# A change to a kernel

A Trainium2 kernel in Tile. Each change is traced through the code before it is run; then its result is given, and at the end why.

## The reference

~~~python
import numpy as np
def setup_inputs():
    m, k, n = 4096, 4096, 4096
    return {
        "a": np.random.randn(m, k).astype(np.float32),
        "b": np.random.randn(k, n).astype(np.float32),
        "alpha": np.float32(0.01),
    }
def reference(a: np.ndarray, b: np.ndarray, alpha: np.float32) -> np.ndarray:
    x = np.matmul(a, b)
    return np.where(x > 0, x, alpha * x)
import numpy as _np_drawn
_drawn = setup_inputs
def setup_inputs():
    _np_drawn.random.seed(242238721)
    return _drawn()
~~~

## The kernel

This version passes the check below. Parts that the changes do not touch are left out, as marked.

~~~python
from contextlib import ExitStack
import concourse.bass as bass
import concourse.tile as tile
from concourse import mybir
from concourse._compat import with_exitstack
from concourse.masks import make_identity
P = 128
DT = mybir.dt.float16
BF16 = mybir.dt.bfloat16
FP32 = mybir.dt.float32
U32 = mybir.dt.uint32
SQUARE = mybir.ActivationFunctionType.Square
I32 = mybir.dt.int32
ADD = mybir.AluOpType.add
SUB = mybir.AluOpType.subtract
MULT = mybir.AluOpType.mult
MAX = mybir.AluOpType.max
MIN = mybir.AluOpType.min
LE = mybir.AluOpType.is_le
GE = mybir.AluOpType.is_ge
X = mybir.AxisListType.X
XY = mybir.AxisListType.XY
KC = 8
KW = KC * P
KU = 4
RUNS = [2, 1]
NT = 512
MT = 4
RM = MT * P
TURNS = [[0], [0, 1], [1, 2, 3], [2, 3]]
CACHED = 2
LAST = 1
OTHERS = (0, 3)
KEPT_T = {CACHED: 1, 0: 2, 3: 2}
KEPT_IN = {(LAST, 0): 0, (LAST, 1): 0, (0, 0): 0, (0, 1): 0, (3, 0): 1, (3, 1): 0}
LATE = (1, 3)
EVEN = 4.0
GREATEST = 1e7
LEAST = 1.0
# ... lines 40 to 47 left out
):
    nc = tc.nc
    M, K = a.shape
# ... lines 51 to 53 left out
    G = M // (2 * RM)
    J = N // (2 * NT)
    small_pool = ctx.enter_context(tc.tile_pool(name="small", bufs=1))
    a_pool = ctx.enter_context(tc.tile_pool(name="ablk", bufs=2))
    x_pool = ctx.enter_context(tc.tile_pool(name="x", bufs=3))
    b_pool = ctx.enter_context(tc.tile_pool(name="bblk", bufs=2))
    a16_pool = ctx.enter_context(tc.tile_pool(name="a16", bufs=3))
    c_pool = ctx.enter_context(tc.tile_pool(name="c", bufs=2))
    dram_pool = ctx.enter_context(tc.tile_pool(name="kept", bufs=1, space=bass.MemoryType.DRAM))
    psum_pool = ctx.enter_context(tc.tile_pool(name="psum", bufs=1, space=bass.MemoryType.PSUM))
    ident = small_pool.tile([P, P], DT, name="ident")
    make_identity(nc, ident)
    ctx.enter_context(tc.manual_schedule())
    w = small_pool.tile([P, NT], DT, name="w")
    nc.vector.memset(w, 0.0)
    x = small_pool.tile([P, 8], FP32, name="x")
    nc.vector.memset(x, 0.0)
    b_two = [x_pool.tile([P, KC // 2, 2 * NT], FP32, name="b_in", tag="x") for _ in range(2)]
    b_in = [b_two[c // 4][:, c % 4, :] for c in range(KC)]
    a_in = x_pool.tile([P, MT, KW], FP32, name="a_in", tag="x")
# ... lines 74 to 81 left out
    wp = psum_pool.tile([P, NT], FP32, name="wp", tag="ps3")
    for _ in range(11):
        nc.tensor.matmul(wp, w[:, :P], w, start=True, stop=True)
    at = {}
    bt = {}
    def new_a(g, h, u):
        if (g, h, u) not in at:
            tag = f"a{h + 1}{u // 2 + 1}"
            at[g, h, u] = a_pool.tile([P, KC // 2, RM, 2], DT, name=tag, tag=tag)
        return at[g, h, u]
    def new_b(j, u, nt):
        if (j, u, nt) not in bt:
            tag = f"b{u // 2 + 1}{nt + 1}"
            bt[j, u, nt] = b_pool.tile([P, KC, NT], DT, name=tag, tag=tag)
        return bt[j, u, nt]
    def load_a(row, k0, kw, tiles, to, dt=DT):
        kc = kw // P
        held = []
        def fetch():
            a16 = a16_pool.tile([P, 4 * tiles, kw // 4], dt, name="a16")
            for q in range(4):
                src = a[row:row + tiles * P, k0 + q * kw // 4:k0 + (q + 1) * kw // 4]
                nc.gpsimd.dma_start(a16[32 * q:32 * q + 32], src.rearrange("(g i) w -> i g w", i=32))
            held.append(a16)
        def turn(t0=0, t1=tiles):
            parts = to(t0, t1)
            n = kc // 2 // len(parts)
            src = (held[0][:, 4 * t0:4 * t1, :].rearrange("p g w -> p (g w)").bitcast(U32)
                   .rearrange("p (g j c) -> p g c j", j=32, c=kc // 2))
            for i, part in enumerate(parts):
                nc.vector.transpose(
                    part.rearrange("p c m e -> p c (m e)").bitcast(U32)
                    .rearrange("p c (g i) -> p g c i", i=32),
                    src[:, :, i * n:(i + 1) * n, :],
                )
        turn.held = held
# ... lines 118 to 121 left out
        tiles = 2 * RUNS[u]
        kw = KW // RUNS[u]
        def piece(mt, tiles, r):
            def to(t0, t1):
                rows = slice((mt + t0) * P, (mt + t1) * P)
                return [new_a(g, h, u)[:, r * kw // P // 2:(r + 1) * kw // P // 2, rows, :]]
            row = ((g * 2 + h) * MT + mt) * P
            return load_a(row, u * KW + r * kw, kw, tiles, to)
# ... lines 130 to 133 left out
    def whole_half(g, h, mt, half):
        def to(t0, t1):
            rows = slice((mt + t0) * P, (mt + t1) * P)
            return [new_a(g, h, 2 * half + k)[:, :, rows, :] for k in range(2)]
        return load_a(((g * 2 + h) * MT + mt) * P, half * 2 * KW, 2 * KW, 1, to)
    def rows_of(mat, u, c, wide, whole):
        if u >= 2 or whole:
            per = 2 * KC
            k0 = u // 2 * 2 * KW
            c += u % 2 * KC
        else:
            per = KC // RUNS[u]
            k0 = u * KW + c // per * per * P
        return mat[k0:k0 + per * P, :].rearrange("(p c) n -> p c n", p=P)[:, c % per:c % per + wide, :]
    def b_rows(j, u, c, wide, nt=None, whole=False):
        n0 = j * 2 * NT + (nt or 0) * NT
        return rows_of(b[:, n0:n0 + (2 * NT if nt is None else NT)], u, c, wide, whole)
    def load_b(j, u, c, wide, nt):
        nc.gpsimd.dma_start(new_b(j, u, nt)[:, c:c + wide, :], b_rows(j, u, c, wide, nt))
    def place(g, h, mt, j, nt):
        row = ((g * 2 + h) * MT + mt) * P
        col = (j * 2 + nt) * NT
        return out[row:row + P, col:col + NT]
    def places(g, h, mt, j, nt):
        row = ((g * 2 + h) * MT + mt) * P
        col = (j * 2 + nt) * NT
        return out[row:row + 2 * P, col:col + NT].rearrange("(m p) n -> p m n", p=P)
    def a_cols(t, c, mt):
        return t[:, c // 2, mt * P:(mt + 1) * P, c % 2]
    def new_bank(i):
        return psum_pool.tile([P, NT], FP32, name="ps", tag=f"ps{i}")
    stats = small_pool.tile([P, 3, 2, 16], FP32, name="stats")
# ... lines 166 to 168 left out
    class Measure:
        def __init__(self, which, parts, pairs, room=None):
            self.which, self.parts, self.pairs, self.room = which, parts, pairs, room
            self.held = []
        def place(self, n):
            if self.room is not None:
                return self.room[n] if isinstance(self.room, list) else self.room[:, n]
            return a16_pool.tile([P, 2048], BF16, name="sq", tag="a16")
        def square(self, n):
            to = self.place(n)
            nc.scalar.activation(to, self.parts[n], SQUARE)
            self.held.append(to)
        def begin(self):
            for n in range(3):
                self.square(n)
        def parts_of_end(self):
            total, *more = self.held[:3]
            nc.vector.tensor_add(total, total, more[0])
            if len(self.held) == 3:
                self.square(3)
            yield
            nc.vector.tensor_add(total, total, more[1])
            yield
            nc.vector.tensor_add(total, total, self.held[3])
            yield
            fold(self.which, total, self.place(2), self.pairs)
            yield
        def end(self):
            for _ in self.parts_of_end():
                pass
    class MeasureInTwo(Measure):
        def begin(self):
            for n in range(2):
                self.square(n)
        def parts_of_end(self):
            total, more = self.held
            for n in (2, 3, None):
                nc.vector.tensor_add(total, total, more)
                if n is not None:
                    nc.scalar.activation(more, self.parts[n], SQUARE)
                yield
            fold(self.which, total, more, self.pairs)
            yield
    def fold(which, total, turned, pairs, weight=1.0):
# ... lines 213 to 218 left out
        r = small_pool.tile([P, 16], FP32, name="r")
# ... lines 220 to 229 left out
    def halves(t):
        t = t.rearrange("p x y -> p (x y)") if len(t.shape) == 3 else t.rearrange("p c m e -> p (c m e)")
        return [t[:, :2048], t[:, 2048:]]
    def mm(ps, h, u, mt, nt, c, first, last):
        nc.tensor.matmul(
            ps, a_cols(at[0, h, u], c, mt), bt[0, u, nt][:, c, :],
            start=first, stop=last,
        )
# ... lines 238 to 260 left out
    def leaky(t):
        nc.vector.scalar_tensor_tensor(t, t, alpha, t, op0=MULT, op1=MAX if alpha <= 1 else MIN)
    def spill(t, h, mt, banks):
        for nt in range(2):
            kept = part[h][:, mt, nt * NT:(nt + 1) * NT]
            if t == 0:
                if nt:
                    nc.vector.tensor_copy(kept, banks[mt, nt])
                else:
                    nc.scalar.copy(kept, banks[mt, nt])
            else:
                nc.vector.tensor_add(kept, banks[mt, nt], kept)
    def leave_first(h, mt):
        kept = part[h][:, mt, :]
        leaky(kept)
        row = (h * MT + mt) * P
        nc.sync.dma_start(out[row:row + P, :2 * NT], kept)
    runs = RUNS[0]
    rw = per * P
    a_rounded = a_pool.tile([P, MT, KW], DT, name="a_rounded", tag="a22")
# ... lines 281 to 294 left out
    def round_a(i, r, tiles):
        k = slice(r * rw, (r + 1) * rw)
        nc.vector.tensor_copy(a_rounded[:, i:i + tiles, k], a_in[:, i:i + tiles, k])
    def turn_a(i, r, tiles):
# ... lines 299 to 302 left out
        else:
            tag = "ps7" if r else f"ps{4 + i}"
            turned = psum_pool.tile([P, per, 2 if r else 1, P], DT, name="turned", tag=tag)
# ... lines 306 to 319 left out
    def round_b(i):
        for nt, copy in ((0, nc.scalar.copy), (1, nc.vector.tensor_copy)):
            copy(new_b(0, 0, nt)[:, i, :], b_in[i][:, nt * NT:(nt + 1) * NT])
    there = {"a": [], "b": []}
    waiting = []
# ... lines 325 to 327 left out
    def mm0(mt, c, nt, stop=False):
        if (mt, nt) == (MT - 1, 1) and not open_bank["late"]:
            late.append(c)
            return
        started = (mt, nt) in banks
        if not started:
            banks[mt, nt] = new_bank(2 * mt + nt)
        mm(banks[mt, nt], 0, 0, mt, nt, c, not started, stop)
    def work(keep=0):
        now = waiting[:len(waiting) - keep]
        del waiting[:len(now)]
        for nt in range(2):
            for mt, c in now:
                mm0(mt, c, nt)
    def ahead(n):
        return next(m for m in range(len(order) - n) if order[n + 1 + m][0] == "b")
    round_a(*order[1][1:])
    for n, (what, i, *more) in enumerate(order):
# ... lines 346 to 366 left out
    room = x_pool.tile([P, 4, KC // 2 * RM], DT, name="room", tag="x")
    part[0] = x_pool.tile([P, MT, 2 * NT], FP32, name="part", tag="x")
# ... lines 369 to 382 left out
    c_rooms = [c_pool.tile([P, 2048], BF16, name="sq", tag=f"c{n % 2}") for n in range(4)]
# ... lines 384 to 386 left out
    junk = small_pool.tile([P, NT], BF16, name="junk")
    rows_made = []
    first_rows = {}
    def square_rows(piece, n, to):
        for q in range(4):
            nc.scalar.activation(junk, piece[:, q, :], SQUARE, accum_out=to[:, 4 * n + q:4 * n + q + 1])
    def square_first(h, n):
        if (h, n) in first_rows:
            return
        if h not in first_rows:
            first_rows[h] = small_pool.tile([P, 16], FP32, name="rows", tag=f"rows{h}")
        first_rows[h, n] = True
        square_rows(turns[4 + 2 * h][n].held[0], n, first_rows[h])
        if n == MT - 1:
            rows_made.append(first_rows[h])
    HALF = NT // 2
    QUARTER = KC * HALF
    last_turn = len(TURNS[-1])
    t_of_b21 = {n: room[:, n - 1] for n in range(1, 5)}
    def quarters_of_first(nt):
        return {(k, n): bt[0, 2 + k, nt][:, :, n * HALF:(n + 1) * HALF] for k in range(2) for n in range(2)}
    for i in range(1, len(steps) - last_turn):
# ... lines 409 to 427 left out
        if first:
            banks = {(mt, nt): new_bank(2 * mt + nt) for mt in range(MT) for nt in range(2)}
            if h not in part:
                part[h] = x_pool.tile([P, MT, 2 * NT], FP32, name="part", tag="x")
# ... lines 432 to 446 left out
        if i == 3:
            one, other = first_columns
            one.begin()
            ends_of_one, ends_of_other = one.parts_of_end(), other.parts_of_end()
            next(ends_of_one)
            other.begin()
            for _ in ends_of_one:
                pass
            next(ends_of_other)
            square_first(0, MT - 1)
        if i == 4:
# ... lines 458 to 464 left out
    kept = dram_pool.tile([2, KU * KW, NT], DT, name="kept")
    kept_t = {(name, j): dram_pool.tile([2, P, KC * NT], DT, name=f"kept_{name}_{j}")
              for name in ("t3", "t2") for j in KEPT_T}
    kept_half = {j: dram_pool.tile([2, 2, P, KC * NT], DT, name=f"kept_half{j}") for j in (LAST, *OTHERS)}
    regions = [(0, j) for j in range(1, J)]
    regions += [(g, j) for g in range(1, G) for j in ([2, 0, 3, 1] if g < G - 1 else [2, 0, 1, 3])]
    def fetch_b(i, quads, ks):
        if i >= len(regions):
            return
        for half, nt in quads:
            for k in ks:
                fetch_unit(i, 2 * half + k, nt)
    def keep_half_unread(j):
        for nt in range(2):
            for k in range(2):
                to = kept_half[j][k, nt].rearrange("p (c n) -> p c n", n=NT)
                for c in range(0, KC, 4):
                    nc.gpsimd.dma_start(to[:, c:c + 4, :], b_rows(j, 2 + k, c, 4, nt))
    def move_t(name, j, t, k, out, queue=nc.sync):
        ends = kept_t[name, j][k], t.rearrange("p c n -> p (c n)")
        queue.dma_start(*(ends if out else ends[::-1]))
    def fetch_unit(i, u, nt, later=False):
        g, j = regions[i]
        half = u // 2
        t = b_pool.tile([P, KC, NT], DT, name="b", tag=f"b{half + 1}{nt + 1}")
# ... lines 490 to 508 left out
    def a_sum(to, x0, x1, op):
        f = lambda t: t.rearrange("p c m e -> p (c m e)")
        nc.vector.tensor_tensor(f(to), f(x0), f(x1), op)
    def new_s(g, name):
        t = whole_s[g, name] = x_pool.tile([P, 2, KC // 2, RM, 2], DT, name=name, tag="x")
        for k in range(2):
            s[g, name, k] = t[:, k]
        return t
# ... lines 517 to 530 left out
    def operand(g, name, k):
        if name[0] == "s":
            return s[g, name, k]
        return at[g, int(name[1]) - 1, 2 * (int(name[2]) - 1) + k]
    def b_sum(to, x0, x1, op):
        f = lambda t: t.rearrange("p c n -> p (c n)")
        nc.vector.tensor_tensor(f(to), f(x0), f(x1), op)
    def measure(i, which, x, y, kind=Measure, at_hand=True):
        if which:
            tiles = [have_b[i, 2 * x + k, y] for k in (ks if at_hand else (0, 1))]
        else:
            tiles = [at[regions[i][0], x, 2 * y + k] for k in range(2)]
        parts = halves(tiles[0]) + halves(tiles[1])
        return kind(which, parts, not which)
    def note_rows(but=0):
        while len(rows_made) > but:
            r = rows_made.pop(0)
            for n, op in enumerate((MAX, MIN, ADD)):
                nc.vector.tensor_tensor(stats[:, n, 0], stats[:, n, 0], r, op)
    def judge(line):
        ends = small_pool.tile([P, 3, 2], FP32, name="ends")
        for n, op in enumerate((MAX, MIN, ADD)):
            nc.vector.tensor_reduce(ends[:, n], stats[:, n], axis=X, op=op)
        lines = dram_pool.tile([P, 6], FP32, name="lines")
# ... lines 555 to 557 left out
        by = line.rearrange("o (p n w) -> o n w p", n=3, w=2)
        most, least, total, ok, more = (
            small_pool.tile([1, 2], FP32, name=name) for name in ("most", "least", "total", "ok", "more"))
# ... lines 561 to 567 left out
        good = small_pool.tile([1, 1], I32, name="good")
# ... lines 569 to 572 left out
    EARLY = {
        (0, 2): [A11], (0, 3): [B11], (1, 0): [B21], (1, 1): [B11], (2, 3): [B21], (2, 1): [B12], (3, 1): [B21],
    }
    IN_C = (3, 0)
    MEASURED = {
# ... lines 578 to 580 left out
    PRODUCTS = [("a11", 0, 0), ("a12", 1, 0), ("s2", 0, 0), ("s3", 0, 1), ("s1", 0, 0), ("a22", 1, 0), ("s4", 1, 1)]
    kept_s2 = dram_pool.tile([2, P, KC * RM], DT, name="kept_s2")
    kept_q = {name: dram_pool.tile([4, P, QUARTER], DT, name=f"kept_q{name}") for name in ("a22", "s4", "s1")}
    made = dram_pool.tile([2, NT], DT, name="made")
    FIRST = {LATE, (2, 0), (2, 3), (3, 0), (3, 1), (3, 3)}
    kept_s3 = dram_pool.tile([P, QUARTER], DT, name="kept_s3")
    kept_x21 = {name: dram_pool.tile([P, QUARTER], DT, name=f"kept_x{name}") for name in ("a22", "s4")}
    side = 0
    def a_quarter(t):
        return t.rearrange("p (c m e) -> p c m e", m=HALF, e=2)
    def b_quarter(t):
        return t.rearrange("p (c n) -> p c n", n=HALF)
    def quarters_of_b(i, half, nt):
        return {(k, n): have_b[i, 2 * half + k, nt][:, :, n * HALF:(n + 1) * HALF]
                for k in range(2) for n in range(2)}
    def quarters_of_a(g, name):
        return {(h, k): operand(g, name, k)[:, :, h * HALF:(h + 1) * HALF, :] for h in range(2) for k in range(2)}
    def t3_of_b(y):
        nc.vector.tensor_tensor(y[0, 1], y[1, 1], y[0, 1], SUB)
    def sums_of_b(y, to, some=(2, 4, 1)):
        tt = nc.vector.tensor_tensor
        f = lambda n: b_quarter(to[n])
        if 2 in some:
            tt(f(2), y[0, 1], y[0, 0], ADD)
        if 4 in some:
            tt(f(4), y[1, 0], f(2), SUB)
        if 1 in some:
            tt(f(1), y[1, 1], f(2), SUB)
# ... lines 609 to 611 left out
        def make(n, x0, x1, op):
            if n not in some:
                return
            made[n] = room(n)
            f = lambda t: made[t].rearrange("p (c m) -> p c m", m=2 * HALF) if isinstance(t, int) else x[t]
            nc.vector.tensor_tensor(f(n), f(x0), f(x1), op)
            if g:
                nc.sync.dma_start(kept_q[name][n - 1], made[n])
# ... lines 620 to 625 left out
    def x21(g, name):
        return operand(g, name, 0)[:, :, HALF:, :]
    def by_chunk(t):
        return t.rearrange("p c m e -> p c (m e)") if len(t.shape) == 4 else t.rearrange("p (c m) -> p c m", m=2 * HALF)
    def keep_x21(g, name):
        if g < G - 1:
            nc.sync.dma_start(by_chunk(kept_x21[name]), by_chunk(x21(g, name)))
    def load_x21(g, name):
        if g:
            for c in range(KC // 2):
                nc.sync.dma_start(by_chunk(x21(g, name))[:, c], by_chunk(kept_x21[name])[:, c])
    def sums_of_s3(g, some, room=None):
        x = {key: by_chunk(q) for key, q in quarters_of_a(g, "s3").items()}
        rooms = s3_rooms(g)
        sx = {n: by_chunk(room) for n, room in rooms.items()}
        for n in some:
            if n == 4:
                sx[4] = by_chunk(room)
            x0, x1, op = {1: (x[1, 0], x[1, 1], ADD), 2: (sx[1], x[0, 0], SUB),
                          3: (x[0, 0], x[1, 0], SUB), 4: (x[0, 1], sx[2], SUB)}[n]
            nc.vector.tensor_tensor(sx[n], x0, x1, op)
            if n == 4:
                nc.sync.dma_start(kept_s3, room)
    def s3_rooms(g):
        return {1: x21(g, "a22"), 2: x21(g, "s4"), 3: x21(g, "s3")}
    def load_sums(name, to, which, queue=nc.sync):
        for n in which:
            queue.dma_start(to[n], kept_q[name][n - 1])
    def quarter_product(xq, yq, to, first=False, by_row=False, banks=1):
        order = [(c, m) for c in range(KC) for m in range(2)]
        if by_row:
            order = [(c, m) for m in range(2) for c in range(KC)]
        for c, m in order:
            rows = slice(m * P, (m + 1) * P)
            nc.tensor.matmul(
                to[m], xq[:, c // 2, rows, c % 2], yq[:, c, :],
                start=first and c == 0 and m < banks, stop=c == KC - 1, skip_group_check=True,
            )
    def into(bank):
        return [bank[:, m * HALF:(m + 1) * HALF] for m in range(2)]
    def pair(bank):
        return bank.rearrange("p (m n) -> p m n", m=2)
    def new_a16(_=None):
        return a16_pool.tile([P, QUARTER], DT, name="q16", tag="a16")
    def load_s2(g, k, later=False):
        t = s[g, "s2", k]
        if later:
            nc.vector.memset(t[:, 0, :1, :1], 0.0)
        nc.sync.dma_start(t.rearrange("p c m e -> p (c m e)"), kept_s2[k])
    def keep_s2(g):
        for k in range(2):
            nc.sync.dma_start(kept_s2[k], s[g, "s2", k].rearrange("p c m e -> p (c m e)"))
    def next_a(g, h, half):
        made = [p for k in range(2) for p in pieces_a(g, h, 2 * half + k)]
        return made
    def leave_in_quarters():
        x = quarters_of_a(0, "a22")
        xf = {key: by_chunk(q) for key, q in x.items()}
        sums = {n: c_pool.tile([P, QUARTER], DT, name="sums", tag=f"c{n % 2}") for n in range(1, 5)}
# ... lines 685 to 689 left out
        def t(nt, n):
            if (nt, n) == (1, 3):
                return b[1][0, 1]
            return b_quarter(t_of_b22[n] if nt else t_of_b21[n])
        def new_t(n, x0, x1, op):
            t_of_b22[n] = new_a16()
            tt(t(1, n), x0, x1, op)
        def more(nt, r, n, bank):
            cols = slice(nt * NT + n * HALF, nt * NT + (n + 1) * HALF)
            block = part[1][:, 2 * r:2 * r + 2, cols]
            nc.vector.tensor_add(block, pair(bank), block)
# ... lines 701 to 756 left out
    Y, Z = [2, 3, 6, 7], [0, 1, 4, 5]
    for i, (g, j) in enumerate(regions):
        ks = (1, 0) if in_quarters else (0, 1)
# ... lines 760 to 762 left out
        B = lambda half, nt, k: have_b[i, 2 * half + k, nt]
        in_first = (g, j) in FIRST
        if in_first:
            shared_bank = Z[1]
            Y, Z = [Z[2], Z[3], Y[0], Z[0]], [Y[1], Y[2], Z[1], Y[3]]
        else:
            Y, Z = Z, Y
        def keep_half(some):
            for nt in some:
                for k in ks if KEPT_IN.get((j, nt)) == g else ():
                    nc.sync.dma_start(kept_half[j][k, nt], B(1, nt, k).rearrange("p c n -> p (c n)"))
# ... lines 774 to 801 left out
        def new_c(side):
            pairs = [c_pool.tile([P, 2, NT], FP32, name="c", tag=f"c{side}") for _ in range(2)]
            return pairs, [pairs[mt // 2][:, mt % 2, :] for mt in range(MT)]
        def onto(y, r, n):
            if in_first:
                return into(y[2 * r + n])
            return [y[2 * r + m][:, n * HALF:(n + 1) * HALF] for m in range(2)]
        def pieces(pairs, banks):
            if in_first:
                return [(pairs[q // 2][:, :, q % 2 * HALF:(q % 2 + 1) * HALF], pair(banks[q])) for q in range(4)]
            return [(pairs[mt // 2][:, mt % 2, :], banks[mt]) for mt in range(MT)]
        def keep(banks, side):
            pairs, kept = new_c(side)
            for to, bank in pieces(pairs, banks):
                nc.scalar.copy(to, bank)
            return pairs, kept
        def add_pieces(pairs, banks):
            for to, bank in pieces(pairs, banks):
                nc.vector.tensor_add(to, bank, to)
# ... lines 821 to 866 left out
        def fifth_in_quarters(y, banks, tq, sx, pairs, between):
# ... lines 868 to 872 left out
            def copied(r, n, bank):
                room = pairs[r][:, :, n * HALF:(n + 1) * HALF]
                nc.scalar.copy(room, pair(bank))
                return room
            def more(r, n, room):
                if in_first:
                    nc.vector.tensor_add(pair(y[2 * r + n]), pair(y[2 * r + n]), room)
                    return
                for m, to in enumerate(onto_y(r, n)):
                    nc.vector.tensor_add(to, to, room[:, m])
# ... lines 883 to 885 left out
            quarter_product(a_quarter(sx[4]), b[1, 1], onto_y(0, 1))
            next(between)
            quarter_product(a_quarter(sx[2]), t(2), into(chain))
            other = copied(0, 1, chain)
            quarter_product(x[1, 1], t(4), onto_y(1, 0))
            more(0, 0, one)
            more(0, 1, other)
            next(between)
            quarter_product(a_quarter(sx[1]), t(1), into(shared), True)
            room = copied(1, 0, shared)
            next(between)
            for r in (0, 1):
                more(r, 1, room)
# ... lines 899 to 915 left out
            def more(r, n, t):
                block = pairs[r][:, :, n * HALF:(n + 1) * HALF]
                nc.vector.tensor_add(block, pair(t), block)
            def following(n, room=None):
                next_s[n] = new_a16() if room is None else room
                load_sums("s4", next_s, (n,), nc.scalar)
            x4 = {key: by_chunk(q) for key, q in quarters_of_a(g, "s4").items()}
            def made_here(n, room=None):
                next_s[n] = new_a16() if room is None else room
                f = lambda t: by_chunk(next_s[t]) if isinstance(t, int) else x4[t]
                x0, x1, op = {1: ((1, 0), (1, 1), ADD), 2: (1, (0, 0), SUB),
                              3: ((0, 0), (1, 0), SUB), 4: ((0, 1), 2, SUB)}[n]
                nc.vector.tensor_tensor(f(n), f(x0), f(x1), op)
# ... lines 929 to 988 left out
        def seventh_in_quarters(y, one, other, tq, sq, between):
# ... lines 990 to 998 left out
            if g:
                quarter_product(sx(4), b[1, 1], onto(y, 0, 1))
            next(between)
            quarter_product(x[1, 1], t(4), onto(y, 1, 0))
            next(between)
            quarter_product(sx(2), t(2), into(one))
            nc.scalar.copy(block(0, 1), pair(one))
            next(between)
            quarter_product(sx(1), t(1), into(other), True)
            next(between)
            nc.vector.tensor_add(block(0, 1), pair(other), block(0, 1))
            quarter_product(sx(3), b[0, 1], into(one))
            for n in (1, 0):
                nc.scalar.copy(block(1, n), pair(one))
            nc.vector.tensor_add(block(1, 1), pair(other), block(1, 1))
            next(between)
            if g == 0:
                quarter_product(sx(4), b[1, 1], onto(y, 0, 1))
            add_pieces(pairs, y)
            return pairs
        def nothing():
            while True:
                yield
# ... lines 1022 to 1056 left out
            nc.vector.tensor_tensor(t(4), b[1, 0], t(2), SUB)
            quarter_product(sx(2), t(2), into(chain))
            nc.scalar.copy(other, chain)
            quarter_product(x[0, 1], b[1, 0], into(one))
            nc.scalar.copy(z[0], one)
            quarter_product(sx(3), t(3), into(chain))
            nc.scalar.copy(third, chain)
            nc.vector.tensor_add(pair(chain), pair(chain), room)
            quarter_product(sx(4), b[1, 1], into(other))
            nc.vector.tensor_add(pair(other), pair(other), room)
            quarter_product(x[1, 1], t(4), into(third))
            z[2] = new_bank(Z[2])
            for to, bank in ((3, chain), (1, other), (2, third)):
                nc.scalar.copy(z[to], bank)
        def seventh_at_the_end(y, one, other, tq, sq, one_more, apart):
            pairs, kept = new_c(side)
            b = quarters_of_b(i, 1, 1)
            x = quarters_of_a(g, "s4")
            t = lambda n: b_quarter(tq[n])
            sx = lambda n: a_quarter(sq[n])
            block = lambda r, n: pairs[r][:, :, n * HALF:(n + 1) * HALF]
            part = lambda t, n: t[:, n * HALF:(n + 1) * HALF]
            of_y = lambda mt, n: onto(y, mt // 2, n)[mt % 2]
            ones = [part(bank, 0) for bank in (one, one_more)]
            ends = [of_y(2, 0), part(apart, 0)]
            nc.scalar.copy(ends[1], of_y(3, 0))
            def more(mt, n, bank):
                nc.vector.tensor_add(part(kept[mt], n), bank, part(kept[mt], n))
            quarter_product(x[0, 0], b[0, 0], ones, True, banks=2)
            for m in range(2):
                nc.scalar.copy(part(kept[m], 0), ones[m])
            for mt in (2, 3):
                nc.scalar.copy(part(kept[mt], 1), of_y(mt, 1))
            quarter_product(x[0, 1], b[1, 0], onto(y, 0, 0))
            for mt in range(2):
                more(mt, 0, of_y(mt, 0))
            leaky(block(0, 0))
            quarter_product(sx(2), t(2), ones)
            for m in range(2):
                nc.scalar.copy(part(kept[m], 1), ones[m])
            quarter_product(sx(1), t(1), into(other), True)
            for r in (1, 0):
                nc.vector.tensor_add(block(r, 1), pair(other), block(r, 1))
            quarter_product(sx(4), b[1, 1], onto(y, 0, 1))
            for mt in range(2):
                more(mt, 1, of_y(mt, 1))
            leaky(block(0, 1))
            even = nc.values_load(good[0:1, 0:1], min_val=0, max_val=1)
            quarter_product(sx(3), b[0, 1], ones, by_row=True)
            for m in range(2):
                more(2 + m, 1, ones[m])
                nc.scalar.copy(part(kept[2 + m], 0), ones[m])
            leaky(block(1, 1))
            quarter_product(x[1, 1], t(4), ends, by_row=True)
            for mt in (2, 3):
                more(mt, 0, ends[mt - 2])
                leaky(part(kept[mt], 0))
            return even, [(place(g, 0, mt, j, 1), kept[mt]) for mt in range(MT)]
        def add(acc, banks):
            for to, bank in zip(acc, banks):
                nc.vector.tensor_add(to, bank, to)
        def add_v():
            for to, more in zip(u2_pairs, v_pairs):
                f = lambda t: t.rearrange("p m n -> p (m n)")
                nc.vector.tensor_add(f(to), f(to), f(more))
        def leave(pairs, h, nt, some=(0, 1)):
            for r, t in enumerate(pairs):
                if r not in some:
                    continue
                leaky(t.rearrange("p m n -> p (m n)"))
                nc.sync.dma_start(places(g, h, 2 * r, j, nt), t)
        if i == 0:
            for u, nt in ((2, 0), (2, 1), (3, 0), (3, 1)):
                fetch_unit(0, u, nt)
            for to, kept_part in stores:
                nc.gpsimd.dma_start(to, kept_part)
            sum_a(g, "s1")
            sum_a(g, "s2")
            first_measure = Measure(0, halves(at[0, 1, 0]) + halves(at[0, 1, 1]), True)
            first_measure.begin()
        coming = {}
        if turning:
            for h in range(2):
                for half in range(2):
                    coming[h, half] = next_a(g + 1, h, half)
        def fetch_a(h, half, n):
            if n == 0:
                coming["rows", h, half] = small_pool.tile([P, 16], FP32, name="rows", tag=f"rows{half}")
            coming[h, half][n][0]()
        def square_a(h, half, n):
            square_rows(coming[h, half][n][1].held[0], n, coming["rows", h, half])
            if n == MT - 1:
                rows_made.append(coming["rows", h, half])
        def turn_a_in(h, half, n):
            coming[h, half][n][1]()
            square_a(h, half, n)
        def bring_a(h, half, some=range(MT)):
            if turning:
                for n in some:
                    fetch_a(h, half, n)
                    turn_a_in(h, half, n)
        y = [new_bank(Y[mt]) for mt in range(MT)]
        z = [None if in_first and mt == 2 else new_bank(Z[mt]) for mt in range(MT)]
        middle, late_ones, fifth, sixth = MEASURED.get((g, j), (None, [], None, None))
        middle = middle and measure(i, *middle)
        late_ones = [measure(i, *x) for x in late_ones]
        first_of_group = i == 0 or regions[i - 1][0] != g
        in_quarters = not turning and (g > 0 or i > 0)
        six_seven = in_quarters and (first_of_group or not g)
        in_fourth = in_quarters and not six_seven
        next_first = not final and regions[i + 1] in FIRST
        second_of_group = in_fourth and regions[i - 2][0] != g
        early = [measure(i, *block, MeasureInTwo if turning and not g else Measure) for block in EARLY.get((g, j), [])]
        have_t2 = g > KEPT_T.get(j, G)
        by_steps = turning and not g
        at_once, afterwards = ([], early) if in_first or have_t2 else (early[:1], early[1:])
        copies_first = bool(at_once) and second_of_group
        if by_steps:
            ends_of_early = at_once[0].parts_of_end()
        if copies_first:
            c_two = [c_pool.tile([P, 2048], BF16, name="sq", tag=f"c{side}") for _ in range(2)]
            at_once[0].room = [*c_two, a16_pool.tile([P, 2048], BF16, name="sq", tag="a16"), c_two[1]]
            for n in range(2):
                at_once[0].square(n)
        if by_steps:
            at_once[0].room = [c_pool.tile([P, 2048], BF16, name="sq", tag=f"c{side}") for _ in range(2)]
        if by_steps:
            b12 = measure(i, *B12)
            b12.begin()
            ends_of_b12 = b12.parts_of_end()
            next(ends_of_b12)
        for m in [] if copies_first else at_once:
            m.begin()
        if first_of_group and g:
            keep_s2(g)
        if (g, j) == LATE:
            fetch_b(i, [(1, 1)], ks)
        if in_first:
            shared = new_bank(shared_bank)
            first_in_quarters(y, shared, z, first_t, first_s)
            new_s(g, "s2")
            load_s2(g, ks[0])
        else:
            product(0, y, True)
        if second_of_group:
            sums_of_s3(g, (2,))
        def t3_sum(k):
            b_sum(B(0, 1, k), B(1, 1, k), B(0, 1, k), SUB)
            if late_s2 and k == ks[0]:
                load_s2(g, ks[1], True)
        def t2_sum(k):
            b_sum(B(0, 0, k), B(0, 1, k), B(0, 0, k), ADD)
            if g == KEPT_T.get(j):
                move_t("t3", j, B(0, 1, k), k, True)
                move_t("t2", j, B(0, 0, k), k, True)
        def new_s2(k):
            a_sum(s[g, "s2", k], s[g, "s1", k], at[g, 0, k], SUB)
        if by_steps:
            next(ends_of_b12)
            new_s2(ks[0])
            t3_sum(ks[0])
            for _ in ends_of_b12:
                pass
        for m in [] if by_steps or copies_first else at_once:
            m.end()
        in_other = lambda n: c_pool.tile([P, QUARTER], DT, name="sums", tag=f"c{1 - side}") if n > 2 else new_a16()
        if copies_first:
            made_of_s1 = {}
            sums_of_a(g, "s1", in_other, some=(1, 2), made=made_of_s1)
            total, more = at_once[0].held
            nc.vector.tensor_add(total, total, more)
        for mt in () if in_first else range(MT):
            nc.scalar.copy(z[mt], y[mt])
        if copies_first:
            sums_of_a(g, "s1", in_other, some=(3, 4), made=made_of_s1)
            for n in (2, 3):
                at_once[0].square(n)
            for n in (2, 3):
                nc.vector.tensor_add(total, total, at_once[0].held[n])
            fold(at_once[0].which, total, at_once[0].place(2), at_once[0].pairs)
        if have_t2:
            for k in ks:
                t = have_b[i, k, 0] = b_pool.tile([P, KC, NT], DT, name="b", tag="b11")
                move_t("t2", j, t, k, False, nc.scalar)
        in_c = (g, j) == IN_C
        if in_c:
            m = measure(i, *B22)
            m.room = [c_pool.tile([P, 2048], BF16, name="sq", tag=f"c{n}") for n in (side, side, 1 - side, 1 - side)]
            for n in range(4):
                m.square(n)
        if second_of_group and not copies_first:
            sums_of_a(g, "s1", new_a16, m.end if in_c else None)
        for m in afterwards:
            m.begin()
            if have_t2:
                m.end()
        if middle:
            middle.begin()
        if by_steps:
            next(ends_of_early)
            new_s2(ks[1])
            t3_sum(ks[1])
            bring_a(0, 0, [0])
            t2_sum(ks[0])
            bring_a(0, 0, [1])
            next(ends_of_early)
            bring_a(0, 0, [2])
            next(ends_of_early)
            t2_sum(ks[1])
            next(ends_of_early)
        elif have_t2:
            if late_s2:
                load_s2(g, ks[1], True)
        else:
            for k in ks:
                t3_sum(k)
                t2_sum(k)
        if middle:
            middle.end()
        if i == 0:
            ends_of_first = first_measure.parts_of_end()
            next(ends_of_first)
        for m in [] if have_t2 else afterwards:
            m.end()
        if final:
            judged = judge(a16_pool.tile([1, P * 6], FP32, name="line", tag="a16"))
            next(judged)
        if (g, j) == (0, LAST):
            for k in ks:
                nc.sync.dma_start(made[k:k + 1], B(0, 0, k)[:1, 0, :])
        keep_half((0,))
        note_rows()
        if first_of_group:
            sum_a(g, "s3")
            for _ in ends_of_first if not g else ():
                pass
            if g:
                sum_a(g, "s4")
        if g:
            bring_a(0, 0, [0])
        product(1, z, False)
        if turning and g:
            b_sum(B(1, 0, ks[0]), B(1, 0, ks[0]), B(0, 0, ks[0]), SUB)
            t3_of_b(quarters_of_b(i, 0, 1))
            bring_a(0, 0, [1, 2])
        u1_pairs, _ = keep(z, side)
        if not g:
            bring_a(0, 0, [3])
        if in_fourth:
            s5 = {n: new_a16() for n in (4, 2, 1)}
            load_sums("s1", s5, (4, 2, 1))
        leave(u1_pairs, 0, 0)
        if g:
            bring_a(0, 0, [3])
        if in_fourth:
            b_sum(B(1, 0, ks[0]), B(1, 0, ks[0]), B(0, 0, ks[0]), SUB)
        if final:
            good = next(judged)
        if i == 0:
            keep_half((1,))
        if i == 1:
            keep_half_unread(0)
        for k in [] if in_fourth else ks[1:] if turning and g else ks:
            b_sum(B(1, 0, k), B(1, 0, k), B(0, 0, k), SUB)
        if turning and g:
            for n in range(3):
                fetch_a(0, 1, n)
        if first_of_group and g:
            keep_x21(g, "s4")
            sums_of_a(g, "s4", new_a16)
        if not g:
            bring_a(0, 1, range(2))
        product(2, y, False)
        if late_ones:
            late_ones[0].begin()
        u2_pairs, u2 = keep(y, 1 - side)
        if g or six_seven:
            t = x_pool.tile([P, 4, QUARTER], DT, name="q", tag="x")
        if in_fourth:
            s5[3] = t[:, 3]
            load_sums("s1", s5, (3,))
            keep_half((1,))
        if turning and g:
            tq, sx4 = {2: t[:, 0], 4: t[:, 1], 1: t[:, 2]}, t[:, 3]
            sums_of_b(quarters_of_b(i, 0, 1), tq, (2, 4, 1))
            nc.sync.dma_start(sx4, kept_s3)
        if in_fourth:
            b_sum(B(0, 0, ks[0]), B(1, 1, ks[0]), B(0, 0, ks[0]), SUB)
            y7 = quarters_of_b(i, 0, 1)
            column_halves = [slice(n * HALF, (n + 1) * HALF) for n in range(2)]
            less_t2 = [(B(1, 0, ks[1])[:, :, n], B(1, 0, ks[1])[:, :, n], B(0, 0, ks[1])[:, :, n]) for n in column_halves]
            into_t1 = [(B(0, 0, ks[1])[:, :, n], B(1, 1, ks[1])[:, :, n], B(0, 0, ks[1])[:, :, n]) for n in column_halves]
            for some in less_t2, into_t1:
                for x in some:
                    nc.vector.tensor_tensor(*x, SUB)
                if g > 1 and some is less_t2:
                    t3_of_b(y7)
        else:
            for k in ks:
                b_sum(B(0, 0, k), B(1, 1, k), B(0, 0, k), SUB)
        if not g:
            bring_a(0, 1, range(2, MT))
        if i == 0:
            sum_a(g, "s4")
        if late_ones:
            late_ones[0].end()
        if six_seven:
            sq = {4: t[:, 3]}
            sums_of_a(g, "a22", lambda n: sq.setdefault(n, sq[4] if n == 4 else new_a16()))
            sq["room"] = t[:, 3]
            if g:
                keep_x21(g, "a22")
        z = [new_bank(Z[mt]) for mt in range(MT)]
        def s3_fourth(room):
            if second_of_group:
                sums_of_s3(g, (4,), room)
            else:
                nc.sync.dma_start(room, kept_s3)
        if in_fourth:
            y6 = quarters_of_b(i, 1, 0)
            t5 = {2: t[:, 0], 1: t[:, 1], 4: t[:, 2]}
            y5 = quarters_of_b(i, 0, 0)
            t3_of_b(y5)
            sums_of_b(y5, t5)
            if g == 1:
                t3_of_b(y7)
            tq, sq = {}, {}
            def for_the_fourth():
                tq[2] = new_a16()
                sums_of_b(y7, tq, (2,))
                yield
                tq[1] = new_a16()
                sums_of_b(y7, tq, (1,))
                s3_fourth(t[:, 0])
                yield
                sq[1] = new_a16()
                load_sums("a22", sq, (1,))
                tq[4] = t[:, 2]
                sums_of_b(y7, tq, (4,))
                yield
            v_pairs, v = new_c(side)
            fifth_in_quarters(y, z, t5, s5, v_pairs, for_the_fourth())
            z = [new_bank(Z[n]) for n in (2, 3, 1, 0)]
            t6 = {2: t[:, 1], 1: t[:, 3], 4: t[:, 2]}
            late = t[:, 0]
            fetch_b(i + 1, [(0, 0)], (1, 0))
            t3_of_b(y6)
            sums_of_b(y6, t6, (2, 1))
            t3_of_b(quarters_of_b(i, 1, 1))
            parts = fourth_by_seeds(z, tq, {**s3_rooms(g), 4: a_quarter(late)}, sq, late, v_pairs)
            for to, bank in parts:
                nc.vector.tensor_add(to, bank, to)
            add_v()
            tq = t6
            sums_of_b(y6, tq, (4,))
        elif turning and g:
            v_pairs, v, parts = fourth_in_quarters(z, tq, {**s3_rooms(g), 4: a_quarter(sx4)})
            if turning:
                for n in range(3):
                    turn_a_in(0, 1, n)
            for n, (to, bank) in enumerate(parts):
                nc.vector.tensor_add(to, bank, to)
            if turning:
                add_v()
            if turning:
                z = [new_bank(Z[mt]) for mt in range(MT)]
                for mt in range(MT):
                    nc.scalar.copy(z[mt], u2[mt])
        else:
            product(3, z, True)
            v_pairs, v = keep(z, side)
        if six_seven:
            tq = {2: t[:, 0], 1: t[:, 1], 4: t[:, 2]}
        fetch_b(i + 1, [(0, 1)], (1, 0) if in_fourth else (0, 1) if turning and g else ks)
        if not g and i:
            keep_half((1,))
        if turning:
            new_s(g + 1, "s2")
            if g:
                bring_a(0, 1, [3])
            note_rows(1)
            for n in range(3):
                fetch_a(1, 0, n)
            turn_a_in(1, 0, 0)
            fetch_a(1, 0, 3)
            for n in () if g else (1, 2):
                turn_a_in(1, 0, n)
            load_x21(g, "a22")
            load_x21(g, "s4")
        for m in late_ones[1:]:
            m.begin()
            m.end()
        if six_seven:
            t3_of_b(quarters_of_b(i, 1, 0))
            sums_of_b(quarters_of_b(i, 1, 0), tq)
            t3_of_b(quarters_of_b(i, 1, 1))
            add_v()
        if not in_fourth:
            product(4, y, False)
        if turning:
            new_s(g + 1, "s1")
        if in_quarters:
            banks = [new_bank(Z[n]) for n in range(MT)]
            tq, sq = sixth_in_quarters(u2_pairs, banks, v_pairs, v, y, tq, sq)
        else:
            add(v, y)
            leave(v_pairs, 1, 1)
        if turning:
            for n in range(1 if g else 3, MT):
# ... lines 1466 to 1480 left out
        if turning:
            bring_a(1, 1, range(3))
            for k in range(2):
                fetch_unit(i + 1, 2 + k, 0, True)
# ... lines 1485 to 1491 left out
        if turning:
            note_rows()
            fetch_a(1, 1, 3)
            coming[1, 1][3][1]()
            for name in ("s1", "s2"):
                sum_a(g + 1, name)
# ... lines 1498 to 1514 left out
        else:
# ... lines 1516 to 1518 left out
            if turning:
                square_a(1, 1, 3)
            leave(kept_c, 0, 1)
        side = 1 - side
    back = dram_pool.tile([MT, P, NT], FP32, name="back")
    about_to_leave = 2 * regions[-1][0], 2 * regions[-1][1] + 1
    with tc.If(even == 0):
        for m in range(M // RM):
            a_blocks = []
            for u in range(KU):
                t = a_pool.tile([P, KC // 2, RM, 2], BF16, name="a", tag=f"a{u // 2 + 1}{m % 2 + 1}")
# ... lines 1530 to 1535 left out
            for n in range(N // NT):
                banks = [new_bank(n % 2 * 4 + mt) for mt in range(MT)]
                cols = slice(n * NT, (n + 1) * NT)
                for u in range(KU):
                    t = b_pool.tile([P, KC, NT], BF16, name="b", tag=f"b{u // 2 + 1}{n % 2 + 1}")
# ... lines 1541 to 1548 left out
                for mt in range(MT):
                    t = c_pool.tile([P, 2, NT], FP32, name="c", tag=f"c{side}")[:, 0]
# ... lines 1551 to 1559 left out
_INS = ['a', 'b', 'alpha']
_OUTS = [((4096, 4096), 'float32')]
_NUMBERS = {'alpha': 0.009999999776482582}
def kernel(**inputs):
# ... lines 1564 to 1570 left out
    for name in _INS:
# ... lines 1572 to 1578 left out
        args.append(nc.dram_tensor(f"in_{name}_dram", a.shape, _mybir.dt.from_np(a.dtype), kind="ExternalInput").ap())
    for i, (shape, dtype) in enumerate(_OUTS):
        dt = _mybir.dt.from_np(_np.dtype(dtype))
        args.append(nc.dram_tensor(f"out_{i}_dram", shape, dt, kind="ExternalOutput").ap())
# ... lines 1583 to 1588 left out
~~~

## The check

Each version is built for the chip and then run in the instruction-level simulator with its race detector on. The run must end, and the outputs must be finite and agree with the reference within bounds. A version can fail by a data race, a semaphore race, a deadlock, NaN or inf, wrong values, a read of memory that it has not written, or a refusal by the build. The simulator fills memory that was never written with NaN and refuses most reads of bytes that still belong to an earlier tile. Tile gives a tile its slot at its first write; tiles of one tag take their slots in the order in which the code first writes them, while other ready work may be reordered; a deadlock over slots is found when the kernel is built.

## Change 1, to the kernel above

~~~diff
--- before.py
+++ after.py
@@ -1254,15 +1254,17 @@
             middle.begin()
         if by_steps:
             next(ends_of_early)
+            t3_sum(ks[1])
+            t2_sum(ks[0])
+            fetch_a(0, 0, 0)
+            square_a(0, 0, 0)
+            next(ends_of_early)
             new_s2(ks[1])
-            t3_sum(ks[1])
-            bring_a(0, 0, [0])
-            t2_sum(ks[0])
+            coming[0, 0][0][1]()
+            t2_sum(ks[1])
             bring_a(0, 0, [1])
             next(ends_of_early)
             bring_a(0, 0, [2])
-            next(ends_of_early)
-            t2_sum(ks[1])
             next(ends_of_early)
         elif have_t2:
             if late_s2:
~~~

### Trace

1. The diff has one hunk, inside `if by_steps:`.
 - `t3_sum(ks[1])` and `t2_sum(ks[0])` move ahead of `new_s2(ks[1])`. They touch B(0,1,k) and B(0,0,k).
 - `bring_a(0, 0, [0])` is split. Fetch and square come first (tag a16, tag rows0, `junk`); the bare turn `coming[0, 0][0][1]()` follows `new_s2(ks[1])` (tag a11).
 - The second `next(ends_of_early)` moves before `new_s2(ks[1])`.
 - `t2_sum(ks[1])` moves from after the third `next` to before `bring_a(0, 0, [1])`.

2. Is the generator advanced the right number of times? `MeasureInTwo.parts_of_end` yields for n = 2, 3 and None, then once after `fold`: four. The old branch has four `next` calls. The new one has the opening call, the added call, the one after `[1]` and the one after `[2]`: four again. The fold is still issued, and no fifth call raises StopIteration.

3. Does an in-place sum overwrite a block before it is measured? `EARLY` gives (0, 3) the entry B11, taken here as tiles `have_b[i, k, 0]` in `ks` order, the same bytes as B(0,0,k). Parts 0 and 1 belong to ks[0], parts 2 and 3 to ks[1]. `begin` squares 0 and 1, the first `next` squares 2, the second squares 3. `t2_sum(ks[0])` follows the squares of 0 and 1. `t2_sum(ks[1])` now sits after the second `next`, hence after the square of part 3. Tile makes the vector write wait for the ScalarE reads, so the measured values are the original ones.

4. Do the sums still get the right inputs? t2 needs t3 for the same k: B(0,1,k) must already hold B(1,1,k) − B(0,1,k). `t3_sum(ks[0])` stands before the branch, with `for _ in ends_of_b12: pass` after it. The B12 squares are all issued by the first `next(ends_of_b12)`, which calls `square(3)`. `t3_sum(ks[1])` comes first in the new run, then t2 for ks[0], later t2 for ks[1]. At g = 0, `KEPT_T` holds only 1 and 2, so no `move_t` store is moved.

5. Does the turn recycle a11 before its last reader? `tag = f"a{h + 1}{u // 2 + 1}"` puts at[0,0,0] and at[0,0,1] in the two a11 slots, and a turn for group 1 needs them. `new_s2(k)` reads `at[g, 0, k]`. New order: `new_s2(ks[0])` earlier, `new_s2(ks[1])`, then `coming[0, 0][0][1]()`. Both vector readers precede the writer on the same in-order queue, so a slot wait cannot point forward. Had the whole `bring_a` moved, the turn would have come before that reader; only fetch and square moved.

6. Is `square_a(0, 0, 0)` legal before the turn? `square_rows` reads `coming[...][1].held[0]`, and `turn.held = held` is filled by `fetch` through `held.append(a16)`, called one line earlier. The square reads the fetched rows, not the turned copy. `fetch_a` with n = 0 makes the rows tile that the square writes first. The previous rows0 tile has its readers in an earlier region's `note_rows()`. Row 0 is squared once, since `turn_a_in` is no longer called for it, and n = 3 still appends to `rows_made`.

7. Can the earlier square block ScalarE in a cycle? The queue is now square of part 2, four row squares, square of part 3. The row squares wait for the gpsimd fetch, which needs one of three a16 slots. B12's tiles there end with `fold`, issued before on VectorE. The early measure has its `room` in the c tag and takes no a16 slot. The fetch depends on neither `new_s2(ks[1])` nor the square of part 3, the operations it was moved across. The second add on VectorE waits only for the square of part 2, which is ahead of the row squares. No cycle appears.

8. a16 pressure: piece 0 stays held until its turn, then piece 1 is fetched; no other a16 tile is requested between, so two of three slots at most. The order of gpsimd fetches stays 0, 1, 2, 3. `junk` is written by ScalarE alone, with Tile's ordering.

9. The bodies of `pieces_a` and `fold` and the MEASURED table are partly left out. If a `middle` held a16 tiles here, the old bring would face the same slots; nothing printed shows a new dependence.

10. The riskiest access is the in-place `t2_sum(ks[1])` over B11. It is closed by the added `next(ends_of_early)` above it, which issues the square of part 3 first. A pass is expected.

Verdict before the run: it passes the check (chance of passing: 94 in 100).

### Result

The version passed the check. It also gave the right result on a Trainium2 chip.

## Why change 1 passed

A near version deadlocked:

~~~text
DeadlockException: Deadlock detected!
Tile a11_2692 (needed by I-2694, InstStreamTranspose from kernel.py::112) is waiting for a slot of tag 'a11' (without tag= or offset=, a tile's tag is its name) of pool 'ablk' (bufs=2); all of that tag's slots are held by a11_127, a11_2691.
Tile a16_2798 (needed by I-2799, InstDMACopy from kernel.py::104) is waiting for a slot of tag 'a16' (without tag= or offset=, a tile's tag is its name) of pool 'a16' (bufs=3); all of that tag's slots are held by a16_2680, a16_2697, a16_2709.
Tile c_2792 (needed by I-2794, InstTensorCopy from kernel.py::816) is waiting for a slot of tag 'c0' of pool 'c' (bufs=2); all of that tag's slots are held by sq_2581, sq_2582.
[cut]
~~~

From that version to this one:

~~~diff
--- before.py
+++ after.py
@@ -1260,6 +1260,6 @@
             square_a(0, 0, 0)
             next(ends_of_early)
+            new_s2(ks[1])
             coming[0, 0][0][1]()
-            new_s2(ks[1])
             t2_sum(ks[1])
             bring_a(0, 0, [1])
~~~

The tight spot is tag `a11`, in pool `ablk` with `bufs=2`. Group 0's two blocks hold both slots, and `new_s2(k)` reads `at[g, 0, k]`, so each block is released only after its own `new_s2`. The first row turn writes new a11 tiles. This version issues `new_s2(ks[1])` immediately before `coming[0, 0][0][1]()`, so both old blocks' sum reads precede the turn.

The near version swapped those two lines. Its message shows a new tile, a11_2691, in one slot and the old a11_127 in the other, while a11_2692, needed by the transpose, waits. Likely a11_127 is the block that `new_s2(ks[1])` reads; the message names no reader. Both are `nc.vector` operations under `manual_schedule`. The read that frees the slot was queued behind the transpose waiting for it.

The other entries are likely consequences: three a16 tiles held, and `sq_2581` and `sq_2582` in `c0`, since the later turns and the fold sit behind the same transpose.

The rule: the last reader of an old tile must be issued before the write needing its slot if both share an in-order queue. It follows from the code's slot count and the message; the Trainium skill's PSUM page states that the VectorE queue is strict FIFO. The version passed on the simulator and, separately, gave the right result on a chip.

The trace in hindsight. The forecast was right, and for the real reason. Step 5 decided it: it placed `new_s2(ks[1])` before the turn on the vector queue and said that moving the whole `bring_a` ahead of that reader would reverse the order, which is the near version's fault.

Step 8 is false in "so two of three slots at most": `fetch` takes its own a16 slot, and no line makes piece 1's fetch wait for piece 0's turn. The near run lists three held a16 tiles, likely pieces 0, 1 and 2, so three is the bound. The conclusion survives, because here the turns release them.

Steps 2 and 3 hold on recount: four yields, four `next` calls. Step 7 is false where it counts the square of part 3 among the operations that the fetch was moved across: the old branch also fetched piece 0 before the `next` that issues that square, and the fetch moved only ahead of `new_s2(ks[1])` and behind `t2_sum(ks[0])`. Its finding of no cycle stands. The doubt of step 9 about left-out bodies is settled for this build and its runs.

To carry over. When a write that recycles a tag's slots is moved among in-place sums, list every remaining reader of the old tiles on the same in-order queue and check that each is issued before that write.
